# A change to a kernel

A Trainium2 kernel in raw Bass. Each change is traced through the code before it is run; then its result is given, and at the end why.

## The inputs

From the reference program:

~~~python
D_MODEL = 1024
BATCH = 1
SEQ = 256
DEPTH = 1
GROUP_HEADS = 4
HEAD_DIM = 64
GROUP_WIDTH = GROUP_HEADS * HEAD_DIM
N_GROUPS = 4
D_MIX = N_GROUPS * GROUP_WIDTH
IN_SIZES = (GROUP_WIDTH, GROUP_WIDTH, GROUP_WIDTH, GROUP_WIDTH, GROUP_HEADS, GROUP_HEADS, GROUP_WIDTH, GROUP_WIDTH, GROUP_WIDTH, GROUP_WIDTH, GROUP_WIDTH, GROUP_WIDTH, GROUP_WIDTH, GROUP_WIDTH, GROUP_WIDTH, GROUP_WIDTH)
N_IN = sum(IN_SIZES)
MLSTM_F_OFFSET = 4 * GROUP_WIDTH + GROUP_HEADS
MLSTM_CHUNK = 64
HGRN_CHUNK = 64
SCONV_WIDTH = 3
MOBA_BLOCK = 256
MOBA_TOPK = 3
MOBA_QCHUNK = 32
REL_BUCKETS = 32
REL_MAX_DIST = 128
N_MEM = 256
CROSS_HEADS = 4
CROSS_HEAD_DIM = 128
CROSS_WIDTH = CROSS_HEADS * CROSS_HEAD_DIM
D_FF = 2816
FFN_CONV_WIDTH = 3
RMS_EPS = 1e-6
NEG_BIG = -1e30
FOX_HEADS = 8
NSA_HEADS = 8
NSA_GROUPS = 2
NSA_HPG = NSA_HEADS // NSA_GROUPS
BRANCH_WIDTH = 512
N_BRANCH = 2
N_NSA_BRANCH = 3
ROPE_DIM = HEAD_DIM // 4
ROPE_THETA = 500000.0
Q_BLOCK = 128
CMP_LEN = 32
def setup_inputs(seed=0):
    out = dict(first_inputs(seed))
    for name, value in second_inputs(seed + 1).items():
        if name != "x":
            out[name + "_2"] = value
    return out
def setup_inputs(seed=0):
    import zlib
    import numpy as np
    out = dict(_drawn_inputs(seed))
    spreads = {}
    factors = {'mlstm_norm': 3.443,
     'hgrn_norm': 3.324,
     'ffn_conv_b': 8.0,
     'norm_mix_2': 8.0,
     'fox_f_bias_2': 64.0,
     'nsa_cmp_pos_2': 8.0,
     'norm_ffn_2': 8.0,
     'peer_u_2': 2.932,
     'norm_final_2': 8.122}
    for name, (base, spread) in spreads.items():
        noise = np.random.default_rng([zlib.crc32(name.encode()), seed]).standard_normal(out[name].shape)
        drawn = base * np.exp(spread * noise) if base else spread * noise
        out[name] = jnp.asarray(drawn.astype(out[name].dtype))
    for name, factor in factors.items():
        out[name] = (out[name] * factor).astype(out[name].dtype)
    return out
~~~

## The kernel

This version passes the check below. Parts that the changes do not touch are left out, as marked.

~~~python
from contextlib import ExitStack
import numpy as np
import concourse.bass as bass
from concourse import mybir
P = 128
T = 256
NT = T // P
DM = 1024
KC = DM // P
PC = 1024
NR = 4
NB = 4
HD = 64
# ... lines 14 to 108 left out
def jobs():
    out = []
    n = {}
    def job(name, sem):
        n[sem] = n.get(sem, 0) + 1
        out.append((name, sem, n[sem]))
# ... lines 115 to 204 left out
JOBS = jobs()
JOB = {name: n for n, (name, _, _) in enumerate(JOBS)}
def build(nc, a):
    with ExitStack() as ctx:
        sems = {}
        def S(name):
            if name not in sems:
                sems[name] = ctx.enter_context(nc.semaphore(name))
            return sems[name]
        BASE = -(-nc.sbuf_base // 32) * 32
        def sb(name, at, n, dt=F32):
# ... lines 216 to 220 left out
        at = 160 + wide
# ... lines 222 to 227 left out
        XH = sb("XH", at, KC * T, F32R).rearrange("p (c t) -> p c t", c=KC)
        XL = sb("XL", at + KC * T, KC * T, F32R).rearrange("p (c t) -> p c t", c=KC)
        at += 2 * KC * T
# ... lines 231 to 237 left out
        acc = ctx.enter_context(nc.psum_tensor("acc", [P, NT, 2, 512], F32))[:]
        accf = acc.rearrange("p t n c -> p t (n c)")
# ... lines 240 to 252 left out
        def C(name, lo=0, n=1):
            at, _ = COLS[name]
            return cols[:, at + lo:at + lo + n]
        ident = K("ident")
        pl = Place(0)
        x = pl.take(NT * DM).rearrange("p (t d) -> p t d", t=NT)
        const = pl.take(NCONST - 256)
        xn = pl.take(NT * DM).rearrange("p (t d) -> p t d", t=NT)
        tmp = pl.take(DM)
        gain = pl.take(DM)
        att = pl.take(3 * 1024)
        attS, attP, attT = (att[:, k * 1024:(k + 1) * 1024].rearrange("p (b n) -> p b n", b=2) for k in range(3))
        squared = att[:, 0:DM]
# ... lines 266 to 292 left out
        memr = area[:, pl.at - NT * DM:pl.at].rearrange("p (t d) -> p t d", t=NT)
        pad = pl.take(2 * 258).rearrange("p (k t) -> p k t", k=2)
        oc = hgD
        relv = gain[:, 0:512]
# ... lines 297 to 324 left out
        mg = pl.take(NT * 2 * DM).rearrange("p (t b n) -> p t b n", t=NT, b=2)
# ... lines 326 to 349 left out
        xkeep = nc.dram_tensor("xkeep", [P, NT * DM], F32).ap()
        ahead = nc.dram_tensor("ahead", [AHEAD, P, T], F32).ap()
        ss, rms_x, rms, rstd = small[:, 0:4], small[:, 4:6], small[:, 6:8], small[:, 8:10]
# ... lines 353 to 361 left out
        bank_ready = [S(f"bank{b}_ready") for b in range(NB)]
        def got(eng, name):
            n = JOB[name]
            eng.wait_ge(bank_ready[n % NB], n // NB + 1)
            return ring[:, n % NB, :]
        def stepper(eng, chain):
            counts = {}
            def link(ins, name=chain):
                counts[name] = counts.get(name, 0) + 1
                ins.then_inc(S(name), 1)
                eng.wait_ge(S(name), counts[name])
# ... lines 373 to 401 left out
        def _(pe):
            mm = nc.tensor.matmul
            def bank(name):
                n = JOB[name]
                if n >= NB:
                    _, sem, value = JOBS[n - NB]
                    pe.wait_ge(S(sem), value)
                return ring[:, n % NB, :]
            def done(ins, name):
                ins.then_inc(bank_ready[JOB[name] % NB], 1)
# ... lines 412 to 414 left out
                ins.then_inc(S("pe_fence"), 1)
                pe.wait_ge(S("pe_fence"), fences[0])
            def piece(key, k):
                q = 2 * SLOT_AT[key] + k
                pe.wait_ge(S("lo_ready"), q + 1)
                return q, q % NR
            def mm3(out, w, x, first, last, q=0):
                ins = mm(out, w[0], x[0], start=first, stop=False)
                if q > 0:
                    ins.then_inc(S("piece_free"), 1)
                mm(out, w[0], x[1], start=False, stop=False)
                return mm(out, w[1], x[0], start=False, stop=last)
            def part(b, f):
# ... lines 428 to 455 stand in the diff
                for c in range(KC):
                    ins = mm3(b[:, 1, :], part(r, lambda z: z[:, c * P:(c + 1) * P]), (XH[:, c, :], XL[:, c, :]),
                              c == 0, c == KC - 1, q if c == 0 else 0)
                done(ins, name)
            def proj_T(name, key):
                b = bank(name).rearrange("p (k t) -> p k t", k=2)
                for k in range(2):
                    q, r = piece(key, k)
                    for c in range(KC):
                        ins = mm3(b[:, k, :], part(r, lambda z: z[:, c * P:(c + 1) * P]), (XH[:, c, :], XL[:, c, :]),
                                  c == 0, c == KC - 1, q if c == 0 else 0)
                done(ins, name)
            def proj_R(name, key):
                b = bank(name).rearrange("p (t n) -> p t n", t=2)
                (q0, r0), (q1, r1_) = piece(key, 0), piece(key, 1)
                for t in range(NT):
                    tok = slice(t * P, (t + 1) * P)
                    for c in range(KC):
                        k = c % 4
                        q = q0 if (t, c) == (0, 0) else q1 if (t, c) == (1, 4) else 0
                        ins = mm3(b[:, t, :], (XH[:, c, tok], XL[:, c, tok]),
                                  part(r0 if c < 4 else r1_, lambda z: z[:, k * 256:(k + 1) * 256]),
                                  c == 0, c == KC - 1, q)
                done(ins, name)
            def proj_acc(use, keys, src):
                last = 2 * len(keys) - 1
                def products(c, q, r, t, free):
                    for n in range(2):
                        tok = slice(t * P, (t + 1) * P)
                        ins = mm3(acc[:, t, n, :], (src[0][:, c, tok], src[1][:, c, tok]),
# ... lines 486 to 488 left out
                for i, key in enumerate(keys[:-1]):
                    if use == 3:
                        pe.wait_ge(S("ffn_hidden"), 2 * i + 2)
                    for k in range(2):
                        q, r = piece(key, k)
                        for t in range(NT):
                            if i == k == 0 and use > 1:
                                pe.wait_ge(S("acc_free"), NT * (use - 2) + t + 1)
                            products(2 * i + k, q, r, t, t == 0)
                if use == 3:
                    pe.wait_ge(S("ffn_hidden"), FC)
                held = [piece(keys[-1], k) for k in range(2)]
                for t in range(NT):
                    for k, (q, r) in enumerate(held):
                        ins = products(last - 1 + k, q, r, t, t == k)
                    ins.then_inc(S("acc_ready"), 1)
            def merge_half(j, t):
# ... lines 506 to 508 left out
                tok = slice(t * P, (t + 1) * P)
                (q0, r0), (q1, r1_) = piece(("merge", j), 0), piece(("merge", j), 1)
                for c in range(KC):
                    k = c % 4
                    q = q0 if (t, c) == (0, 0) else q1 if (t, c) == (1, 4) else 0
                    ins = mm3(b, (XH[:, c, tok], XL[:, c, tok]),
                              part(r0 if c < 4 else r1_, lambda z: z[:, k * 256:(k + 1) * 256]),
                              c == 0, c == KC - 1, q)
                if t:
                    ins.then_inc(S("merge_done"), 1)
            def gate_T(out, w, lo, n):
                for c in range(KC):
                    ins = mm3(out, (w[0][:, c, lo:lo + n], w[1][:, c, lo:lo + n]), (XH[:, c, :], XL[:, c, :]),
                              c == 0, c == KC - 1)
                return ins
            def rows_to_T(name, src, c0, n=2):
                b = bank(name).rearrange("p (c t) -> p c t", c=2)
                for ci in range(n):
                    for t in range(NT):
                        ins = nc.tensor.transpose(b[:, ci, t * P:(t + 1) * P],
                                                  src[:, t, (c0 + ci) * P:(c0 + ci + 1) * P], ident)
                done(ins, name)
            def score(u):
# ... lines 532 to 535 left out
                b = bank(("score", u))
                tok = slice(t * P, (t + 1) * P)
                for i in EVEN_ODD[len(heads)]:
# ... lines 539 to 542 left out
                    r = slice((h % 2) * HD, (h % 2) * HD + HD)
# ... lines 544 to 549 left out
                    else:
                        g, hp = h // 4, h % 4
                        r = slice(g * HD, g * HD + HD)
# ... lines 553 to 557 left out
                done(ins, ("score", u))
            def turn(u):
                kind, t, heads, n = UNITS[u]
                b = bank(("turn", u))
                pe.wait_ge(S("att_exp"), u + 1)
                k = min(n, P)
                for i in range(len(heads) * n // k):
                    ins = nc.tensor.transpose(b[0:k, i * P:(i + 1) * P], attP[:, u % 2, i * k:(i + 1) * k], ident)
                done(ins, ("turn", u))
            def pv(u):
                kind, t, heads, n = UNITS[u]
                b = bank(("pv", u))
# ... lines 570 to 590 left out
                done(ins, ("pv", u))
# ... lines 592 to 616 left out
            def level(lv):
                pe.wait_ge(S("hg_x"), lv + 1)
                for t in range(NT):
                    b = bank(("hG", lv, t))
                    for h in EVEN_ODD[4]:
                        if h == 1:
                            fence(ins)
                        r = slice((h % 2) * HD, (h % 2) * HD + HD)
# ... lines 625 to 630 left out
                    done(ins, ("hG", lv, t))
            ML = [(0, [0, 1], slice(0, T)), (0, [2, 3], slice(0, T)), (1, [0, 1, 2, 3], slice(P, T))]
            def mlstm_unit(u):
                s, heads, tok = ML[u]
                n = tok.stop - tok.start
                b = bank(("mD", u))
                for i, h in enumerate(heads):
                    ins = mm(b[:, i * n:(i + 1) * n], sel4[0:4, h, :], gi[0:4, 6, tok], start=True, stop=True)
                done(ins, ("mD", u))
                b = bank(("mQK", u))
                for i in EVEN_ODD[len(heads)]:
# ... lines 642 to 644 left out
                    r = slice((h % 2) * HD, (h % 2) * HD + HD)
                    ins = mm(b[:, i * n:(i + 1) * n], TT["mk"][r, h // 2, s * P:(s + 1) * P], TT["mq"][r, h // 2, tok],
                             start=True, stop=True)
                done(ins, ("mQK", u))
            input_slot(0)
            pe.wait_ge(S("gw_split"), 1)
            gw1 = tuple(z[:, 0:64].rearrange("p (c n) -> p c n", c=KC) for z in (gwh, gwl))
            b = bank(("gate",)).rearrange("p (k t) -> p k t", k=2)
            for k in range(2):
                ins = gate_T(b[0:4, k, :], gw1, 4 * k, 4)
            done(ins, ("gate",))
            input_slot(1)
            pe.wait_ge(S("rel_ready"), 1)
            done(mm(bank(("bias",))[0:4, :], C("rel", 0, 4)[0:33], K("oh")[0:33], start=True, stop=True), ("bias",))
# ... lines 659 to 712 left out
            for i in Y_ORDER:
                src, sem, v = ((hm, "hn_done", 1), (ya, "att_out", len(ATT1)), (ho, "hn_done", 2))[i]
                pe.wait_ge(S(sem), v)
# ... lines 716 to 736 left out
            for i, key in enumerate(T2):
# ... lines 738 to 741 left out
                if i == 0:
                    gw2 = tuple(z[:, 64:320].rearrange("p (c n) -> p c n", c=KC) for z in (gwh, gwl))
                    done(gate_T(bank(("gate2",))[0:32, 0:T], gw2, 0, 32), ("gate2",))
                if i == 1:
                    pe.wait_ge(S("gate2_copied"), 1)
                    b = bank(("ngT",))
                    for t in range(NT):
                        ins = nc.tensor.transpose(b[:, 32 * t:32 * t + 32], gates2[0:32, t * P:(t + 1) * P], ident[0:32, 0:32])
                    done(ins, ("ngT",))
# ... lines 751 to 756 left out
            for i in range(3):
                b = bank(("rope", i)).rearrange("p (k t) -> p k t", k=2)
                for k in range(2):
                    ins = mm(b[:, k, :], K("rot"), t2[:, 2 * i + k, :], start=True, stop=True)
                done(ins, ("rope", i))
            pe.wait_ge(S("kw_split"), 1)
            b = bank(("crow",))[0:2 * NCMP].rearrange("p (j s n) -> p j s n", j=2, s=2)
# ... lines 764 to 773 left out
            done(ins, ("crow",))
            pe.wait_ge(S("acc_free"), NT * 3)
            merge_half(0, 0)
            pe.wait_ge(S("crow_copied"), 1)
            b = bank(("chid",))
            for j in range(2):
                for s in range(2):
                    ins = mm(b[:, 32 * j:32 * j + 30], crow[:, j, s], ident[0:30, 0:30], start=s == 0, stop=s == 1)
            done(ins, ("chid",))
            merge_half(0, 1)
            pe.wait_ge(S("chid_done"), 1)
            done(mm(bank(("ck2",))[:, 0:30], C("w2k", 0, 128), chid[:, 0, 0:30], start=True, stop=True), ("ck2",))
            def compressed_keys():
                pe.wait_ge(S("ck2_done"), 1)
                done(mm(bank(("crot",))[:, 0:30], K("rot"), ckc[:, 0, 0:30], start=True, stop=True), ("crot",))
                b = bank(("cv2",))
                for g in range(2):
                    ins = mm(b[0:NCMP, g * HD:(g + 1) * HD], chid[:, 1, g * NCMP:(g + 1) * NCMP], C("w2v", 0, 64),
                             start=True, stop=True)
                done(ins, ("cv2",))
# ... lines 794 to 802 left out
            proj_acc(5, [("branch", i) for i in range(2, 4)], (XH[:, 4:8], XL[:, 4:8]))
            for t in range(NT):
                pe.wait_ge(S("merged"), t + 1)
                for h in range(2):
                    b = bank(("mT", 2 * t + h))
                    for i in range(4):
                        c = 4 * h + i
                        ins = nc.tensor.transpose(b[:, i * P:(i + 1) * P], mg[:, t, 0, c * P:(c + 1) * P], ident)
                    done(ins, ("mT", 2 * t + h))
# ... lines 812 to 819 left out
            for t in range(NT):
                for q in range(4):
                    b = bank(("ps", t, q))
# ... lines 823 to 825 left out
                    done(ins, ("ps", t, q))
            pe.wait_ge(S("acc_free"), NT * 6)
            def hidden_ahead(n, k, chunks=range(KC)):
# ... lines 829 to 833 left out
                for c in chunks:
                    w = part(r, lambda z: z[:, c * P:(c + 1) * P])
                    ins = mm(o, w[0], XH[:, c, :], start=c == 0, stop=False)
                    if c == 0:
                        ins.then_inc(S("piece_free"), 1)
                    mm(o, w[0], XL[:, c, :], start=False, stop=False)
                    ins = mm(o, w[1], XH[:, c, :], start=False, stop=c == KC - 1)
                if chunks[-1] == KC - 1:
                    ins.then_inc(S("early_hidden"), 1)
            def routes_T(t):
# ... lines 844 to 846 left out
                for k in range(3):
                    ins = nc.tensor.transpose(turned_routes[:, k, :], rout[:, k, :], ident)
                ins.then_inc(S("routes_turned"), 1)
            pe.nop().then_inc(S("early_gelu"), 2)
# ... lines 851 to 858 left out
            for q in range(NB):
                _, sem, value = JOBS[n0 - NB + q]
                if sem != "pad_free":
                    pe.wait_ge(S(sem), value)
            pe.nop().then_inc(S("hot_used"), 2)
# ... lines 864 to 877 left out
            pe.nop().then_inc(S("ex_used"), 2)
            pe.wait_ge(S("tabled"), T // 4 + 4)
            def hidden(q, r, b):
                pe.wait_ge(S("lo_ready"), q + 1)
                for c in range(KC):
                    w = part(r, lambda z: z[:, c * P:(c + 1) * P])
                    ins = mm(ring[:, b, 0:T], w[0], XH[:, c, :], start=c == 0, stop=False)
                    if c == 0:
                        ins.then_inc(S("piece_free"), 1)
                    mm(ring[:, b, 0:T], w[0], XL[:, c, :], start=False, stop=False)
                    ins = mm(ring[:, b, 0:T], w[1], XH[:, c, :], start=False, stop=c == KC - 1)
                ins.then_inc(S("ex_hidden"), 1)
            def spread(n, b, q, r, start=False, stop=False):
                pe.wait_ge(S("lo_ready"), q + 1)
                pe.wait_ge(S("ex_coef"), n + 3)
                for t in range(NT):
                    tok = slice(t * P, (t + 1) * P)
# ... lines 895 to 902 left out
                    if stop:
                        ins.then_inc(S("acc_ready"), 1)
# ... lines 905 to 911 left out
            hidden(EC, EC % NR, 0)
            with pe.Fori(0, REST // EU - 1) as i:
                for b in range(EU):
                    q = 2 * b + 1
                    hidden(EC + q + 2 * EU * i, (EC + q) % NR, (b + 1) % EU)
                    spread(EU * i + (AHEAD + b), b, EC + q + 1 + 2 * EU * i, (EC + q + 1) % NR)
            for n in range(NKEY - EU, NKEY):
                if n < NKEY - 1:
                    hidden(piece_u(n + 1), piece_u(n + 1) % NR, (n + 1) % EU)
                spread(n, n % EU, piece_v(n), piece_v(n) % NR, stop=n == NKEY - 1)
        @block.scalar
        def _(act):
            link = stepper(act, "act_step")
# ... lines 925 to 933 stand in the diff
                    act.wait_ge(S("resid" if t else "resid_first"), resid)
                    root_of(x[:, t, :], t, rms_x)
            def acc_roots(use):
# ... lines 937 to 943 stand in the diff
                    act.wait_ge(S("piece_free"), (q if isinstance(q, int) else q[0]) - NR + 1)
                A(hi[:, r, :], raw[:, r, :], ACT.Copy).then_inc(S("hi_ready"), 1)
            def feed(key):
                q = 2 * SLOT_AT[key] + 2
                for q in (q, q + 1):
                    if q < npiece:
# ... lines 950 to 960 stand in the diff
                link(A(XH[:, c:c + 2, :], b, ACT.Copy), "xh_ready")
            def copy_job(name, dst, sem, func=ACT.Copy):
                b = got(act, name)
                link(A(dst, b[:, 0:dst.free_size()] if dst.ndim == 2 else
                       b.rearrange("p (k t) -> p k t", k=2)[:, :, 0:dst.shape[2]], func), sem)
            def merge_copy(j):
                act.wait_ge(S("merge_done"), j + 1)
                link(A(mg[:, :, j // 4, (j % 4) * 256:(j % 4) * 256 + 256],
                       acc[:, j % 4 // 2, j % 2, :].rearrange("p (t n) -> p t n", t=2), ACT.Copy), "merge_gated")
            def attention(units, u0):
                for i in range(len(units) + 1):
                    if i < len(units):
                        u = u0 + i
                        kind, t, heads, n = UNITS[u]
                        act.wait_ge(S("att_max"), u + 1)
                        for k in range(len(heads)):
                            ins = A(attP[:, u % 2, k * n:(k + 1) * n], attS[:, u % 2, k * n:(k + 1) * n], ACT.Exp,
                                    bias=amx[:, u % 4, k:k + 1], accum_out=asum[:, u % 4, k:k + 1])
                        link(ins, "att_exp")
                    if units is ATT3 and i == 0:
                        link(A(cvr[0:NCMP].rearrange("p g d -> p (g d)"), got(act, ("cv2",))[0:NCMP, 0:P], ACT.Copy),
# ... lines 982 to 991 left out
                    if i >= 1:
                        u = u0 + i - 1
                        kind, t, heads, n = UNITS[u]
                        b = got(act, ("turn", u))
                        k = min(n, P)
                        m = len(heads) * n // k * P
                        if u >= 2:
                            got(act, ("pv", u - 2))
                        link(A(attT[0:k, u % 2, 0:m], b[0:k, 0:m], ACT.Copy), "att_turned")
# ... lines 1001 to 1005 left out
            def load_gain(k, dst):
                act.dma_start(dst, bass.AP(a["gains"].tensor, k * DM, [[0, P], [1, DM]])).then_inc(S("ld_gain"), 16)
# ... lines 1008 to 1011 left out
            for t in range(NT):
                act.wait_ge(S(f"ld_x{t}"), 16)
                root_of(x[:, t, :], t, rms_x)
            act.wait_ge(S("ld_cols"), 16)
            link(A(gwh, cols[:, COLS["wg1"][0]:COLS["wg1"][0] + 320], ACT.Copy), "gwh_ready")
# ... lines 1017 to 1020 left out
            for t in range(NT):
                root_of(memr[:, t, :], t, rms)
            def input_copy(i):
                name = T1[i][0]
                b = got(act, ("T1", i)).rearrange("p (k t) -> p k t", k=2)
                func = {"hf": ACT.Sigmoid, "hq": ACT.Silu}.get(name, ACT.Identity)
                A(TT[name][:, 0, :], b[:, 0, :], func, bias=C("b1", 2 * i))
                link(A(TT[name][:, 1, :], b[:, 1, :], func, bias=C("b1", 2 * i + 1)), "t1_copied")
# ... lines 1029 to 1037 left out
            b = got(act, ("gate",)).rearrange("p (k t) -> p k t", k=2)
            link(A(gi[0:4, 0, :], b[0:4, 0, :], ACT.Identity, bias=C("bi")[0:4]))
            link(A(gi[0:4, 1, :], b[0:4, 1, :], ACT.Identity, bias=C("bf")[0:4]), "gates_copied")
            link(A(gi[0:4, 2, :], gi[0:4, 1, :], ACT.Abs))
            link(A(gi[0:4, 2, :], gi[0:4, 2, :], ACT.Exp, scale=-1.0))
# ... lines 1043 to 1046 left out
            link(A(relv[0:4, :], got(act, ("bias",))[0:4, :], ACT.Copy), "relvec_copied")
# ... lines 1048 to 1054 left out
            link(A(gi[0:4, 3, :], gi[0:4, 7, :], ACT.Exp, scale=-1.0), "ml_em")
# ... lines 1056 to 1068 left out
            load_gain(0, gain)
# ... lines 1070 to 1088 left out
            load_gain(1, gain)
# ... lines 1090 to 1100 left out
            load_gain(2, gain)
            norm_T(3, "g_ffn")
            act.wait_ge(S("gpad_zero"), 1)
            for f in range(FC + 1):
                if f < FC:
                    feed(("up", f))
                    b = got(act, ("up", f))
                    link(A(gpad[:, f % 2, 2:258], b[:, 0:T], ACT.Copy), "ff_gate")
# ... lines 1109 to 1118 left out
            for i in range(7):
                feed(T2[i])
                if i == 1:
                    b = got(act, ("gate2",))
                    link(A(cb[0:8, 0, :], b[0:8, 0:T], ACT.Identity, bias=C("foxb")[0:8]), "flog_copied")
                    link(A(gates2[0:32], b[0:32, 0:T], ACT.Sigmoid), "gate2_copied")
                    link(A(cb[0:8, 1, :], cb[0:8, 0, :], ACT.Abs))
                    link(A(cb[0:8, 1, :], cb[0:8, 1, :], ACT.Exp, scale=-1.0))
                    link(A(cb[0:8, 1, :], cb[0:8, 1, :], ACT.Ln, bias=1.0), "fox_ln")
                if i < 4:
                    b = got(act, ("T2", i)).rearrange("p (k t) -> p k t", k=2)
                    c = 2 * (i % 2)
                    A(foxh[0:HD, i // 2, c:c + 2, 0, :], b[0:HD], ACT.Copy)
                    link(A(foxh[HD:P, i // 2, c:c + 2, 1, :], b[HD:P], ACT.Copy), "t2_copied")
                else:
                    copy_job(("T2", i), t2[:, 2 * i - 8:2 * i - 6, :], "t2_copied")
                if i == 1:
                    link(A(ng, got(act, ("ngT",))[:, 0:64].rearrange("p (t n) -> p t n", t=NT)[:, :, 8:32], ACT.Copy), "ng_ready")
            for j, name in enumerate((("kc",), ("vc",))):
                feed(name)
                b = got(act, name).rearrange("p (k t) -> p k t", k=2)
                A(kc2[0:HD, j, :, :], b[0:HD], ACT.Copy)
                A(kc2[HD:P, j, :, T - 1:T], b[HD:P, :, T - 1:T], ACT.Copy)
                link(A(kc2[HD:P, j, :, 0:T - 1], b[HD:P, :, 1:T], ACT.Copy), "t2_copied")
# ... lines 1143 to 1149 left out
            link(A(crow.rearrange("p j s n -> p (j s n)"), got(act, ("crow",))[0:2 * NCMP], ACT.Copy), "crow_copied")
            feed(("merge", 0))
            b = got(act, ("chid",))
# ... lines 1153 to 1157 left out
            link(A(ckc[:, 0, 0:30], got(act, ("ck2",))[:, 0:30], ACT.Copy), "ck2_done")
# ... lines 1159 to 1165 left out
            for i in range(4):
                link(A(XH[:, 4 * (i % 2):4 * (i % 2) + 4, i // 2 * P:(i // 2 + 1) * P],
                       got(act, ("mT", i)).rearrange("p (c t) -> p c t", c=4), ACT.Copy), "mTh_ready")
# ... lines 1169 to 1178 left out
            for t in range(NT):
                for q in range(4):
                    b = got(act, ("ps", t, q))
                    link(A(ps[:, t, 4 * q:4 * q + 4, :].rearrange("p k n -> p (k n)"), b, ACT.Copy), "ps_copied")
# ... lines 1183 to 1193 left out
            for k in range(2):
                act.nop().then_inc(S(f"early_out{k}"), 16)
# ... lines 1196 to 1206 left out
            act.nop().then_inc(S("tabled"), 4)
            with act.Fori(0, AHEAD_TABLE // 4) as i:
                for j in range(4):
                    round_ahead(ROUTES_AT[1] + j, i)
                    for q in (2 * j, 2 * j + 1):
                        g = 8 * i + q
                        act.wait_ge(S("hot_used"), g + 3)
                        A(table[:, bass.ds(4 * g, 4), :], ring[:, q % NB, :].rearrange("p (t n) -> p t n", t=4),
                          ACT.Copy).then_inc(S("tabled"), 1)
# ... lines 1216 to 1256 left out
            load_gain(3, gain)
# ... lines 1258 to 1260 left out
        def _(pool):
            G = nc.gpsimd
            pool.wait_ge(S("acc_ready"), NT * 3)
# ... lines 1264 to 1267 left out
            def heads(e):
                return ident[0:8, 0:8].rearrange("p (c e) -> p c e", e=2)[:, :, e].unsqueeze(2).to_broadcast([8, 4, T])
# ... lines 1270 to 1276 left out
            G.tensor_copy(foxh[64:72, 0, :, 0, :], decays(4)).then_inc(S("fox_rows"), 1)
            G.tensor_copy(foxh[0:8, 0, :, 1, :], decays(4)).then_inc(S("fox_rows"), 1)
            G.tensor_copy(foxh[96:104, 1, :, 0, :], decays(5)).then_inc(S("fox_rows"), 1)
            G.tensor_copy(foxh[32:40, 1, :, 1, :], decays(5)).then_inc(S("fox_rows"), 1)
        @block.vector
        def _(dve):
            link = stepper(dve, "dve_step")
            V = nc.vector
            tt, ts, stt = V.tensor_tensor, V.tensor_scalar, V.scalar_tensor_tensor
            roots = [0]
            def inverse(t, src):
                roots[0] += 1
                dve.wait_ge(S("rms"), roots[0])
                link(V.reciprocal(rstd[:, t:t + 1], src[:, t:t + 1]))
# ... lines 1291 to 1307 stand in the diff
                rest[0] += 1
                dve.wait_ge(S("xh_ready"), rest[0])
                link(tt(XL[:, c:c + 2, :], b, XH[:, c:c + 2, :].bitcast(F32), ALU.subtract), sem)
            rest = [0]
            def remainder(q, r):
                dve.wait_ge(S("hi_ready"), q + 1)
                tt(lo[:, r, :], raw[:, r, :], hi[:, r, :].bitcast(F32), ALU.subtract).then_inc(S("lo_ready"), 1)
            def feed(key):
                q = 2 * SLOT_AT[key] + 2
                remainder(q, q % NR)
                remainder(q + 1, (q + 1) % NR)
# ... lines 1319 to 1328 stand in the diff
                        u = u0 + i
                        kind, t, heads, n = UNITS[u]
                        m = len(heads)
                        b = got(dve, ("score", u))[:, 0:m * n].rearrange("p (h s) -> p h s", h=m)
                        if u >= 2:
                            dve.wait_ge(S("att_exp"), u - 1)
                        o = attS[:, u % 2, 0:m * n].rearrange("p (h s) -> p h s", h=m)
                        scale = P ** -0.5 if kind == "cross" else HD ** -0.5
                        if kind == "moba":
                            bias = (rel0 if t == 0 else rel1)[:, heads[0]:heads[0] + m, :]
                        elif kind == "cmp":
                            bias = K("maskC", t * NCMP, NCMP).unsqueeze(1).to_broadcast([P, m, n])
                        else:
                            bias = K("maskR", t * 256, n).unsqueeze(1).to_broadcast([P, m, n])
                        if kind == "cross":
                            link(ts(o, b, scale, None, ALU.mult), "att_scaled")
                        else:
                            link(stt(out=o, in0=b, scalar=scale, in1=bias, op0=ALU.mult, op1=ALU.add), "att_scaled")
                        link(V.tensor_reduce(amx[:, u % 4, 0:m], o, AX.X, ALU.max, negate=True), "att_max")
                    if units is ATT3 and i == 0:
                        link(tt(ckc[:, 1, 0:30], got(dve, ("crot",))[:, 0:30], K("sinc"), ALU.mult), "crot_done")
                        link(tt(ckc[:, 2, 0:30], ckc[:, 0, 0:30], K("cosc"), ALU.mult))
                        link(tt(ckc[:, 2, 0:30], ckc[:, 2, 0:30], ckc[:, 1, 0:30], ALU.add), "cmpk_ready")
# ... lines 1352 to 1361 left out
                    if i >= 2:
# ... lines 1363 to 1368 left out
                        if kind in ("cmp", "slc", "win"):
# ... lines 1370 to 1372 left out
                            if kind == "cmp":
                                link(ts(ars[:, 0:m], ars[:, 0:m], K("valid", t, 1), None, ALU.mult))
                        b = got(dve, ("pv", u))[:, 0:m * d].rearrange("p (h d) -> p h d", h=m)
                        r = ars[:, 0:m].unsqueeze(2).to_broadcast([P, m, d])
                        at = slice(heads[0] * d, (heads[0] + m) * d)
                        dst = {"moba": ya, "cross": oc, "fox": ofox}.get(kind, onsa)[:, t, at]
                        dst3 = dst.rearrange("p (h d) -> p h d", h=m)
                        if kind in ("slc", "win"):
                            o = ott[:, 0:m * d]
                            link(tt(o.rearrange("p (h d) -> p h d", h=m), b, r, ALU.mult))
                            link(tt(dst, dst, o, ALU.add), "att_out")
                        else:
                            link(tt(dst3, b, r, ALU.mult), "att_out")
            def head_sums(k, src):
                s8 = src.rearrange("p t (h d) -> p (t h) d", h=4)
                sq = tmp[:, 0:512].rearrange("p (k d) -> p k d", k=8)
                link(tt(sq, s8, s8, ALU.mult))
                link(V.tensor_reduce(hnm[k], sq, AX.X, ALU.add))
                link(ts(hnm[k], hnm[k], 1.0 / HD, EPS, ALU.mult, ALU.add), "hn_ms")
            def head_norm(k, src, g, gates):
                s8 = src.rearrange("p t (h d) -> p (t h) d", h=4)
# ... lines 1394 to 1396 left out
                link(tt(src, src, g.unsqueeze(1).to_broadcast([P, NT, GW]), ALU.mult))
                dve.wait_ge(S("gates_ready"), 1)
                link(tt(src, src, gates, ALU.mult), "hn_done")
# ... lines 1400 to 1407 left out
            link(tt(gwl, gw, gwh.bitcast(F32), ALU.subtract), "gw_split")
            normed(memr, rms)
            dve.wait_ge(S("ld_const"), 16)
            dve.wait_ge(S("ld_masks"), 16)
            link(V.memset(C("rel", 0, 4)[32:33], NEG), "rel_ready")
            link(V.tensor_copy(sel4[0:4], ident[0:4, 0:4].unsqueeze(2).to_broadcast([4, 4, P])), "sel_ready")
            link(tt(lbw[:, 0:2], C("lb", 0, 2), C("lb", 0, 2), ALU.subtract), "lb_shift")
# ... lines 1415 to 1418 left out
            link(ts(row[3], row[1], 0.0, None, ALU.min))
            link(tt(row[3], row[3], row[2], ALU.subtract))
            link(V.memset(row[7], 1.0))
            link(V.tensor_tensor_scan(row[4], row[7], row[3], 0.0, ALU.mult, ALU.add))
            link(tt(row[2], row[0], row[4], ALU.subtract))
# ... lines 1424 to 1426 left out
            link(ts(row[6], row[5], -1.0, None, ALU.mult))
            link(tt(row[7], row[4], row[5], ALU.add), "ml_rows")
# ... lines 1429 to 1431 left out
            link(tt(lbw[:, 6:8], lbw[:, 4:6], lbw[:, 4:6], ALU.subtract))
            link(ts(lbw[:, 0:2], lbw[:, 6:8], -1.0, 1.0, ALU.mult, ALU.add))
# ... lines 1434 to 1436 left out
            for c in range(2):
                link(ts(TT["hf"][:, c, :], TT["hf"][:, c, :], lbw[:, c:c + 1], lbw[:, 6 + c:7 + c], ALU.mult, ALU.add))
            link(ts(hgX[:, 0, :], g, 1e-18, None, ALU.max), "hg_f")
            link(ts(hk, g, -1.0, 1.0, ALU.mult, ALU.add), "hg_x")
            def exponents(lv):
                D = hgD[:, lv % 2, :]
                if lv <= 7:
# ... lines 1444 to 1447 left out
                    tt(Dv[:, :, 0:h], mid, gv[:, :, 0:h], ALU.subtract)
                    if lv <= 6:
                        link(tt(Dv[:, :, h:B], gv[:, :, h:B], mid, ALU.subtract), "hg_d")
                    else:
                        link(V.tensor_copy(Dv[:, :, h:B], gv[:, :, h:B]), "hg_d")
                else:
                    Dv, gv = (z.rearrange("p (c k t) -> p c k t", c=2, k=4) for z in (D, g))
                    last = [gv[:, :, k, 63:64].to_broadcast([P, 2, 64]) for k in range(4)]
                    tt(Dv[:, :, 1, :], last[1], gv[:, :, 1, :], ALU.subtract)
                    V.tensor_copy(Dv[:, :, 2, :], gv[:, :, 2, :])
                    tt(Dv[:, :, 3, :], gv[:, :, 3, :], last[2], ALU.add)
                    link(tt(Dv[:, :, 0, :], last[0], gv[:, :, 0, :], ALU.subtract))
                    link(tt(Dv[:, :, 0, :], Dv[:, :, 0, :], last[1], ALU.add), "hg_d")
# ... lines 1461 to 1468 left out
            def kept(lv):
                for t in range(NT):
                    b = got(dve, ("hG", lv, t)).rearrange("p (h t) -> p h t", h=4)
                    mask = K("lvl", lv * P, P).bitcast(U32).unsqueeze(1).to_broadcast([P, 4, P])
                    link(V.copy_predicated(hgA[:, t], mask, b), "hg_kept")
            def row_copy(i):
                name = R1[i][0]
                b = got(dve, ("R1", i)).rearrange("p (t n) -> p t n", t=2)
                bias = rows1[:, i * GW:(i + 1) * GW]
                if name == "mv":
                    for t in range(NT):
                        ins = tt(v1[:, t, :, 0:HD], b[:, t, :].rearrange("p (h d) -> p h d", h=4),
                                 bias.rearrange("p (h d) -> p h d", h=4), ALU.add)
                        link(ins, "r1_copied" if t else "dve_step")
                else:
                    link(tt(RR[name], b, bias.unsqueeze(1).to_broadcast([P, NT, GW]), ALU.add), "r1_copied")
            feed(IN1[3])
            dve.wait_ge(S("hg_ln"), 1)
            link(V.tensor_tensor_scan(g, K("reset"), hgX[:, 1, :], 0.0, ALU.mult, ALU.add))
# ... lines 1488 to 1499 left out
            link(V.tensor_copy(hgA[:, 2], got(dve, ("hOff",)).rearrange("p (h t) -> p h t", h=4)), "hg_off")
            link(V.tensor_copy(rc.rearrange("p q t h -> p (q t h)"), got(dve, ("mgT",))[:, 0:16]), "mgT_copied")
            ML = [(0, [0, 1], T), (0, [2, 3], T), (1, [0, 1, 2, 3], P)]
            def mlstm_arg(u):
                s, heads, n = ML[u]
                b = got(dve, ("mD", u))
                for i, h in enumerate(heads):
                    ins = stt(out=EW[:, u % 2, i * n:(i + 1) * n], in0=b[:, i * n:(i + 1) * n], scalar=rc[:, 0, s, h:h + 1],
                              in1=K("maskT", 0, n), op0=ALU.add, op1=ALU.add)
                link(ins, "ml_arg")
            def mlstm_weight(u):
                dve.wait_ge(S("ml_exp"), u + 1)
                link(stt(out=WT[:, u, :], in0=got(dve, ("mQK", u)), scalar=HD ** -0.5, in1=EW[:, u % 2, :],
# ... lines 1513 to 1520 left out
            for c in range(2):
                o = yc[:, c, :]
                link(ts(o, pad[:, c, 0:256], C("sconv", c), None, ALU.mult))
                link(stt(out=o, in0=pad[:, c, 1:257], scalar=C("sconv", 2 + c), in1=o, op0=ALU.mult, op1=ALU.add))
                link(stt(out=o, in0=pad[:, c, 2:258], scalar=C("sconv", 4 + c), in1=o, op0=ALU.mult, op1=ALU.add))
# ... lines 1526 to 1633 left out
            for br in range(2):
                feed(("branch", 2 * br))
                feed(("branch", 2 * br + 1))
                for t in range(NT):
                    dve.wait_ge(S("acc_ready"), NT * (3 + br) + t + 1)
# ... lines 1639 to 1649 left out
            for t in range(NT):
                dve.wait_ge(S("acc_ready"), NT * 5 + t + 1)
                link(tt(x[:, t, :], x[:, t, :], accf[:, t, :], ALU.add), "resid" if t else "resid_first")
            dve.nop().then_inc(S("acc_free"), NT)
# ... lines 1654 to 1758 left out
            dve.nop().then_inc(S("ex_coef"), 2)
            def coefficients(n, b, g=None, column=None):
# ... lines 1761 to 1766 left out
                tt(cl[:, b % 2, :], g, ch[:, b % 2, :].bitcast(F32), ALU.subtract).then_inc(S("ex_coef"), 1)
# ... lines 1768 to 1797 left out
            dve.nop().then_inc(S("x_wanted"), 1)
            dve.wait_ge(S("x_back"), 16)
            for t in range(NT):
                dve.wait_ge(S("acc_ready"), NT * 6 + t + 1)
# ... lines 1802 to 1810 left out
        at, w = CONST[name]
# ... lines 1812 to 1928 left out
        at, w = COLS[name]
# ... lines 1930 to 1963 left out
~~~

## The check

Each version is built for the chip and then run in the instruction-level simulator with its race detector on. The run must end, and the outputs must be finite and agree with the reference within bounds. A version can fail by a data race, a semaphore race, a deadlock, NaN or inf, wrong values, a read of memory that it has not written, or a refusal by the build. The simulator fills memory that was never written with NaN and refuses most reads of bytes that still belong to an earlier tile. The race detector takes semaphore waits and drains, with what follows from them, as order. Queue order serves between TensorE's matmuls and transposes, except in the row-tile case below; on another engine it does not order a compute instruction's write after an earlier compute instruction's read, whatever the distance. It also counts as data races, when nothing orders them, two engines on one PSUM bank and 32-partition quadrant, reads included; two matmuls from different row tiles of one tiling mode into one bank and quadrant; and two Pool instructions in which different Q7 cores both read or both write the same 16 partitions, the cores being counted from each operand's start partition. A wait on an engine's compute instruction covers its earlier compute instructions. Most reads of SBUF or PSUM bytes last written under another tensor's name are refused, padding included.

## Change 1, to the kernel above

~~~diff
--- before.py
+++ after.py
@@ -428,28 +428,29 @@
                 return f(hi[:, b, :]), f(lo[:, b, :])
             X2 = (XH, XL)
             def norm_T(k):
+                banks = [bank(("xn", k, j)).rearrange("p (i t) -> p i t", i=2) for j in range(4)]
                 for t in range(NT):
-                    pe.wait_ge(S("xn_ready"), NT * k + t + 1)
-                    for h in range(2):
-                        b = bank(("xn", k, 2 * t + h))
-                        for i in range(4):
-                            c = 4 * h + i
-                            ins = nc.tensor.transpose(b[:, i * P:(i + 1) * P], xn[:, t, c * P:(c + 1) * P], ident)
-                        done(ins, ("xn", k, 2 * t + h))
+                    for c in range(KC):
+                        if c % 4 == 0:
+                            pe.wait_ge(S("xn_ready"), 2 * (NT * k + t) + 1 + c // 4)
+                        ins = nc.tensor.transpose(banks[c // 2][:, c % 2, t * P:(t + 1) * P], xn[:, t, c * P:(c + 1) * P],
+                                                  ident)
+                        if t and c % 2:
+                            done(ins, ("xn", k, c // 2))
             def proj_fresh(name, key, k):
                 b = bank(name).rearrange("p (k t) -> p k t", k=2)
                 q, r = piece(key, 0)
                 for c in range(KC):
-                    if c % 4 == 0:
-                        pe.wait_ge(S("xnh_ready"), 4 * k + 3 + c // 4)
+                    if c % 2 == 0:
+                        pe.wait_ge(S("xnh_ready"), 4 * k + 1 + c // 2)
                     wh, wl = part(r, lambda z: z[:, c * P:(c + 1) * P])
                     ins = mm(b[:, 0, :], wh, XH[:, c, :], start=c == 0, stop=False)
                     if c == 0 and q > 0:
                         ins.then_inc(S("piece_free"), 1)
                     mm(b[:, 0, :], wl, XH[:, c, :], start=False, stop=False)
                 for c in range(KC):
-                    if c % 4 == 0:
-                        pe.wait_ge(S("xT_ready"), 4 * k + 3 + c // 4)
+                    if c % 2 == 0:
+                        pe.wait_ge(S("xT_ready"), 4 * k + 1 + c // 2)
                     wh, _ = part(r, lambda z: z[:, c * P:(c + 1) * P])
                     mm(b[:, 0, :], wh, XL[:, c, :], start=False, stop=c == KC - 1)
                 q, r = piece(key, 1)
@@ -925,9 +926,9 @@
             A = nc.scalar.activation
             def root_ready():
                 link(A(small[:, 159:160], fixc[:, 0:1], ACT.Sqrt))
-            def root_of(src, t, out):
+            def root_of(src, t, out, sem="act_step"):
                 at = ss[:, t:t + 1] if out is rms else ss[:, NT + t:NT + t + 1]
-                link(A(squared, src, ACT.Square, accum_out=at))
+                link(A(squared, src, ACT.Square, accum_out=at), sem)
                 link(A(out[:, t:t + 1], at, ACT.Sqrt, scale=1.0 / DM, bias=eps), "rms")
             def x_roots(resid):
                 for t in range(NT):
@@ -937,7 +938,7 @@
                 root_ready()
                 for t in range(NT):
                     act.wait_ge(S("acc_ready"), NT * (use - 1) + t + 1)
-                    root_of(accf[:, t, :], t, rms)
+                    root_of(accf[:, t, :], t, rms, "acc_squared")
             def round_piece(q, r):
                 act.wait_ge(S(f"raw{r}"), 16 * (q // NR + 1) if isinstance(q, int) else q[1])
                 if not isinstance(q, int) or q >= NR:
@@ -950,11 +951,10 @@
                         round_piece(q, q % NR)
             def norm_T(k, g):
                 for j in range(4):
-                    t, h = j // 2, j % 2
-                    b = got(act, ("xn", k, j))
-                    for i in range(4):
-                        c = 4 * h + i
-                        ins = A(XH[:, c, t * P:(t + 1) * P], b[:, i * P:(i + 1) * P], ACT.Copy, scale=C(g, c))
+                    b = got(act, ("xn", k, j)).rearrange("p (i t) -> p i t", i=2)
+                    for i in range(2):
+                        c = 2 * j + i
+                        ins = A(XH[:, c, :], b[:, i, :], ACT.Copy, scale=C(g, c))
                     link(ins, "xnh_ready")
             def turned(name, c):
                 b = got(act, name).rearrange("p (c t) -> p c t", c=2)
@@ -1291,17 +1291,18 @@
             def normed(src, root):
                 for t in range(NT):
                     inverse(t, root)
-                    link(ts(xn[:, t, :], src[:, t, :], rstd[:, t:t + 1], None, ALU.mult), "xn_ready")
+                    for h in range(2):
+                        half = slice(h * DM // 2, (h + 1) * DM // 2)
+                        ins = ts(xn[:, t, half], src[:, t, half], rstd[:, t:t + 1], None, ALU.mult)
+                        ins.then_inc(S("xn_ready"), 1)
             def rest_norm(k, g):
                 for j in range(4):
-                    t, h = j // 2, j % 2
-                    b = got(dve, ("xn", k, j))
+                    b = got(dve, ("xn", k, j)).rearrange("p (i t) -> p i t", i=2)
                     dve.wait_ge(S("xnh_ready"), 4 * k + j + 1)
-                    for i in range(4):
-                        c = 4 * h + i
-                        at = slice(t * P, (t + 1) * P)
-                        ins = stt(out=XL[:, c, at], in0=b[:, i * P:(i + 1) * P], scalar=C(g, c),
-                                  in1=XH[:, c, at].bitcast(F32), op0=ALU.mult, op1=ALU.subtract)
+                    for i in range(2):
+                        c = 2 * j + i
+                        ins = stt(out=XL[:, c, :], in0=b[:, i, :], scalar=C(g, c),
+                                  in1=XH[:, c, :].bitcast(F32), op0=ALU.mult, op1=ALU.subtract)
                     link(ins, "xT_ready")
             def rest_turned(name, c, sem):
                 b = got(dve, name).rearrange("p (c t) -> p c t", c=2)
@@ -1319,10 +1320,11 @@
             def post_norm(use):
                 dve.wait_ge(S("ld_gain"), 16 * use)
                 for t in range(NT):
+                    dve.wait_ge(S("acc_squared"), NT * (use - 1) + t + 1)
+                    link(tt(tmp, accf[:, t, :], gain, ALU.mult), "acc_free")
                     inverse(t, rms)
-                    link(stt(out=tmp, in0=accf[:, t, :], scalar=rstd[:, t:t + 1], in1=gain, op0=ALU.mult, op1=ALU.mult),
-                         "acc_free")
-                    link(tt(x[:, t, :], x[:, t, :], tmp, ALU.add), "resid" if t else "resid_first")
+                    link(stt(out=x[:, t, :], in0=tmp, scalar=rstd[:, t:t + 1], in1=x[:, t, :], op0=ALU.mult, op1=ALU.add),
+                         "resid" if t else "resid_first")
             def attention(units, u0):
                 for i in range(len(units) + 2):
                     if i < len(units):
~~~

### Trace

1. The hunks, in order.
- PE `norm_T`: takes all four ring banks first. Bank j now holds chunks 2j and 2j+1 for all 256 tokens, and `xn_ready` counts two per token tile.
- PE `proj_fresh`: waits on `xnh_ready` and `xT_ready` every two chunks, from 4k+1.
- ACT `root_of`: takes a semaphore name for the Square. `acc_roots` passes the new `acc_squared`.
- ACT `norm_T`: writes `XH[:, c, :]` over 256 columns, two chunks per bank.
- DVE `normed`: two half-row writes of `xn`, each incrementing `xn_ready`, without `link`.
- DVE `rest_norm`: writes `XL[:, c, :]`, two chunks per bank.
- DVE `post_norm`: multiplies `accf` by `gain` into `tmp` and frees acc, then takes the reciprocal, then folds `tmp*rstd` into `x`.

2. Counts of `xn_ready`. `normed` adds 2 per t, so 4 per call. PE waits `2 * (NT * k + t) + 1 + c // 4`. For k=0: t=0, c=0 gives 1; c=4 gives 2; t=1 gives 3 and 4. For k=3, t=1, c=4: 2·7+2 = 16, which is 4 calls of 4. The half for h=0 covers columns 0..511, chunks 0..3; h=1 covers chunks 4..7. Each chunk is written before its transpose. Both increments come from one engine in sequence. Any user of `xn_ready` in a left-out line is not visible.

3. Does removing `link` from the `xn` write leave something on DVE unordered? The `ts` reads `rstd[:, t]`, whose reciprocal is linked in `inverse`. The wait in `inverse(1)` covers the t=0 halves. The t=1 halves are followed by `rest_norm`, whose `got` waits for transposes that themselves waited for `xn_ready`. The next write of `rstd` or `xn` is therefore ordered. For `normed(memr, rms)`, the printed next linked DVE instruction, `link(V.memset(C("rel", 0, 4)[32:33], NEG), "rel_ready")`, also covers it. Closed.

4. Is `xn` overwritten while PE still reads it? Bank 3's `done` sits on the last transpose, t=1, c=7, and a wait on it covers all earlier transposes. `rest_norm` reaches j=3 before the call ends. Where `rest_norm` sits relative to the following `normed` is partly left out, but the diff does not move it.

5. Banks. `bank(("xn", k, j))` for j=0..3 waits for the four jobs ahead of each, n-4 to n-1 if the four are adjacent; `jobs()` is left out. Taking them up front asks nothing of this norm's own transposes, only earlier releases. Could PE wait for a release that needs these transposes? The old code already needed the fourth bank before ACT and DVE could finish `norm_T`, but had produced three banks by then. A cycle would need an earlier job's copy, or something that copy waits for, to stand after the first xn bank in its engine's program. In the printed lines of ACT and DVE no such cycle appears. For the next job, `bank` waits on the release of `("xn", k, 0)`, which ACT and DVE give without further PE work.

6. Bank contents and readiness. At t=0 the transposes fill columns 0..127 of each 256-column half in banks 0..3; at t=1 columns 128..255. `if t and c % 2` fires at c=1,3,5,7, once for each of banks 0..3, in job order. So `bank_ready` gets one increment per bank, as `got` expects. ACT reads bank 0 while PE writes bank 1; DVE reads bank j only after `xnh_ready` 4k+j+1, which is after ACT's last read of bank j. The Trainium skill's PSUM page says two engines on one bank and quadrant collide, reads included; here they are ordered. Transposes do not accumulate onto one another, so the `first_mm` clearing rule costs nothing: it clears bits and leaves the data of the t=0 columns.

7. `proj_fresh`. Chunk c needs j = c//2. ACT increments `xnh_ready` after both chunks of j: c=0 waits 4k+1, c=2 waits 4k+2, c=6 waits 4k+4. The increment sits on the second activation and covers the first. The `XL` loop is the same with `xT_ready`. Before, 4k+3 stood for the second token tile; now one increment completes both tiles. A left-out wait for the full 4k+4 keeps its meaning.

8. Does ACT overwrite `XH`, or DVE overwrite `XL`, too early? Both first wait for bank 0, whose `done` follows all earlier matmuls on PE. PE had also waited for `xn_ready`, which follows DVE's earlier reads of `XH`. Ordered.

9. Operands. `b[:, i, :]` is [128, 256] fp32 in PSUM, `XH[:, c, :]` and `XL[:, c, :]` are [128, 256], and each `stt` has one PSUM tensor input. In `post_norm`, `tt` has accf in PSUM and `gain` in SBUF; the new `stt` has `tmp` and `x` in SBUF, both starting at partition 0. All legal under the one-PSUM-input rule. `out` equals `in1` element for element.

10. `acc_squared`. ACT adds one per t in `acc_roots`; DVE waits `NT * (use - 1) + t + 1`: 1 and 2 for use 1, 5 and 6 for use 3. Gains 0..2 match post_norm's `ld_gain` waits of 16, 32 and 48. On ACT, `link` under the new name still waits before the Sqrt reads `at`. DVE reads acc tile t only after ACT's Square has finished; the Sqrt reads only `ss`. Tile 0 uses banks 0 and 1 of acc, tile 1 banks 2 and 3, so Square of t=1 beside `tt` of t=0 does not meet.

11. `acc_free` now comes before the reciprocal. Can something it released overwrite a value still needed? PE may rewrite acc tile t: its last readers, Square and `tt`, are complete. `gain` is last read by `tt`, so a reload ordered after either `acc_free` or `resid` is safe. `tmp` is rewritten at t=1 only after the linked `stt` of t=0.

12. `rms[:, t]` was formerly protected through `acc_free`, since the reciprocal preceded it. Does the next `acc_roots` now race with it? Between two uses ACT runs `x_roots`, which waits for `resid_first` and `resid`; those follow the reciprocals on DVE. The call lines are left out, but the fresh norm needs `rms_x`, which `x_roots` makes, and PE needs `xn_ready` behind it. The read is ordered before the rewrite.

13. Values. (acc·gain)·rstd + x equals the old product up to fp32 rounding. `inverse` calls keep their order, so `roots[0]` still pairs with `rms` increments.

14. Weighing. No fault was found. The riskiest new access is DVE's early read of `accf` before the root exists; `dve.wait_ge(S("acc_squared"), NT * (use - 1) + t + 1)` closes it against ACT. The residual risk is in left-out users of `xn_ready` and the job list. The forecast is a pass.

Verdict before the run: it passes the check (chance of passing: 87 in 100).

### Result

The version passed the check.

## Why change 1 passed

A near version failed with a data race:

~~~text
PsumBankConflict: PSUM bank conflict (core 0): Activation READ(acc) and the earlier DVE READ(acc) both use PSUM bank 4, partitions 0-31, and nothing orders them: the earlier instruction is DVE instruction #216 and engine Activation is only synchronized with DVE instructions through #213.
Prior Instruction I-9372 : DVE TensorTensor wait:S[acc_ready]>=1 out=[dt.float32@sb_area_59_set+7664:[[35000, 128], [1, 1024]]] in=[dt.float32@acc_set:[[2048, 128], [1, 1024]], dt.float32@sb_area_59_set+8688:[[35000, 128], [1, 1024]]] op=AluOpType.mult  update:S[acc_gained]++1
[cut]
~~~

From that version to this one (the hunks that bear on the fault; 2 others are left out):

~~~diff
--- before.py
+++ after.py
@@ -926,7 +927,7 @@
             def root_ready():
                 link(A(small[:, 159:160], fixc[:, 0:1], ACT.Sqrt))
-            def root_of(src, t, out):
+            def root_of(src, t, out, sem="act_step"):
                 at = ss[:, t:t + 1] if out is rms else ss[:, NT + t:NT + t + 1]
-                link(A(squared, src, ACT.Square, accum_out=at))
+                link(A(squared, src, ACT.Square, accum_out=at), sem)
                 link(A(out[:, t:t + 1], at, ACT.Sqrt, scale=1.0 / DM, bias=eps), "rms")
             def x_roots(resid):
@@ -938,5 +939,5 @@
                 for t in range(NT):
                     act.wait_ge(S("acc_ready"), NT * (use - 1) + t + 1)
-                    root_of(accf[:, t, :], t, rms)
+                    root_of(accf[:, t, :], t, rms, "acc_squared")
             def round_piece(q, r):
                 act.wait_ge(S(f"raw{r}"), 16 * (q // NR + 1) if isinstance(q, int) else q[1])
@@ -1317,10 +1321,9 @@
                 dve.wait_ge(S("ld_gain"), 16 * use)
                 for t in range(NT):
-                    dve.wait_ge(S("acc_ready"), NT * (use - 1) + t + 1)
-                    link(tt(tmp, accf[:, t, :], gain, ALU.mult), "acc_gained")
+                    dve.wait_ge(S("acc_squared"), NT * (use - 1) + t + 1)
+                    link(tt(tmp, accf[:, t, :], gain, ALU.mult), "acc_free")
                     inverse(t, rms)
                     link(stt(out=x[:, t, :], in0=tmp, scalar=rstd[:, t:t + 1], in1=x[:, t, :], op0=ALU.mult, op1=ALU.add),
                          "resid" if t else "resid_first")
-                    dve.nop().then_inc(S("acc_free"), 1)
             def attention(units, u0):
                 for i in range(len(units) + 2):
~~~

The easiest place to break was DVE's early read of `accf` in `post_norm`, now taken before the root exists. Both ACT's Square in `acc_roots` and DVE's `tt(tmp, accf[:, t, :], gain, ALU.mult)` become ready on the same `acc_ready` count, and both read acc tile t.

In the version before, `inverse(t, rms)` came first. Its wait on `rms` put DVE's read after the Sqrt, and so after the Square. The change moves the read ahead of that wait, so something else must order it. `dve.wait_ge(S("acc_squared"), NT * (use - 1) + t + 1)` does: the Square raises `acc_squared`, and `acc_free` then releases the tile after both reads.

The near version waited on `acc_ready` in DVE instead. Its message names an Activation READ(acc) and the DVE TensorTensor `wait:S[acc_ready]>=1`, `update:S[acc_gained]++1`, both on PSUM bank 4, partitions 0-31. The Activation instruction's line is cut; it is likely the Square of tile 0.

The deciding rule is the stated check: two engines on one bank and quadrant, reads included, need an order. The Trainium skill's PSUM page agrees, with ScalarE-read against VectorE-read measured as a collision on trn2.

The trace in hindsight. The forecast was right. Step 10 decided it, and step 14 named the same access and line; the near run shows that the ordering was needed.

One slip. Step 10: "the Sqrt reads only `ss`". It also reads `eps`, through `bias=eps`; it does not read acc, so the conclusion stands.

Step 5 (job order), step 4 (place of `rest_norm`) and step 12 (`x_roots` between two uses) rested partly on left-out lines. The pass settles for the simulator that no race or deadlock arises there.

To carry over. When a PSUM read on one engine is moved ahead of a wait that followed another engine's read of that bank, check that a new wait orders the two reads; waiting only for the matmul does not.
